# A change to a kernel

A Trainium2 kernel in raw Bass. Each change is traced through the code before it is run; then its result is given, and at the end why.

## The inputs

From the reference program:

~~~python
D_MODEL = 1024
BATCH = 1
SEQ = 512
DEPTH = 1
DEC_BATCH = 8
DEC_SEQ = 4
PAST_LEN = 2048
PAGE_SIZE = 128
CONV_W = D_MODEL // 2
CONV_K = 3
HEAD_DIM = 64
N_HEADS = (D_MODEL // 2) // HEAD_DIM
N_KV = 2
GROUP = N_HEADS // N_KV
ATT_W = N_HEADS * HEAD_DIM
KV_W = N_KV * HEAD_DIM
WINDOW = 128
Q_BLOCK = WINDOW
ATT_SCALE = HEAD_DIM ** -0.5
N_BRANCH = 2
IN_W = 3 * CONV_W + ATT_W + 2 * KV_W + N_BRANCH * D_MODEL
N_EXPERTS = 32
TOP_K = 4
D_FF = D_MODEL
SWIGLU_ALPHA = 1.702
SWIGLU_LIMIT = 7.0
MOE_BLOCK = 128
PLE_DIM = 256
RMS_EPS = 1e-5
kernel_name = "hybrid_gated_conv_swa_moe_step"
_drawn_inputs = setup_inputs
def setup_inputs(seed: int = 0) -> dict:
    key = jax.random.key(seed)
    ks = jax.random.split(key, 32)
    f32 = jnp.float32
    wb = min(WINDOW, PAST_LEN)
    nrm = lambda k, shape, s: jax.random.normal(k, shape, f32) * s
    gain = lambda k, shape: 1.0 + 0.01 * jax.random.normal(k, shape, f32)
    return {
        "x_prompt": nrm(ks[0], (BATCH, SEQ, D_MODEL), 1.0),
        "x_sample": nrm(ks[1], (DEC_BATCH, DEC_SEQ, D_MODEL), 1.0),
        "state_conv": nrm(ks[2], (DEPTH, DEC_BATCH, CONV_K - 1, CONV_W), 0.5),
        "cache_k": nrm(ks[3], (DEPTH, DEC_BATCH, wb, N_KV, HEAD_DIM), 1.0),
        "cache_v": nrm(ks[4], (DEPTH, DEC_BATCH, wb, N_KV, HEAD_DIM), 1.0),
        "p_prompt": nrm(ks[5], (DEPTH, BATCH, SEQ, PLE_DIM), 1.0),
        "p_sample": nrm(ks[6], (DEPTH, DEC_BATCH, DEC_SEQ, PLE_DIM), 1.0),
        "g_mix": gain(ks[7], (DEPTH, D_MODEL)),
        "w_in": nrm(ks[8], (DEPTH, D_MODEL, IN_W), D_MODEL ** -0.5),
        "conv_w": nrm(ks[9], (DEPTH, CONV_K, CONV_W), CONV_K ** -0.5),
        "sinks": nrm(ks[10], (DEPTH, N_HEADS), 0.5),
        "w_branch": nrm(ks[11], (DEPTH, N_BRANCH, CONV_W, D_MODEL), CONV_W ** -0.5),
        "w_out": nrm(ks[12], (DEPTH, D_MODEL, D_MODEL), D_MODEL ** -0.5),
        "g_ffn": gain(ks[13], (DEPTH, D_MODEL)),
        "w_router": nrm(ks[14], (DEPTH, D_MODEL, N_EXPERTS), D_MODEL ** -0.5),
        "b_router": nrm(ks[15], (DEPTH, N_EXPERTS), 0.01),
        "w_up": nrm(ks[16], (DEPTH, N_EXPERTS, D_MODEL, 2 * D_FF), D_MODEL ** -0.5),
        "b_up": nrm(ks[17], (DEPTH, N_EXPERTS, 2 * D_FF), 0.01),
        "w_down": nrm(ks[18], (DEPTH, N_EXPERTS, D_FF, D_MODEL), D_FF ** -0.5),
        "b_down": nrm(ks[19], (DEPTH, N_EXPERTS, D_MODEL), 0.01),
        "g_ple": gain(ks[20], (DEPTH, D_MODEL)),
        "w_ple_gate": nrm(ks[21], (DEPTH, D_MODEL, D_MODEL), D_MODEL ** -0.5),
        "w_ple": nrm(ks[22], (DEPTH, PLE_DIM, D_MODEL), PLE_DIM ** -0.5),
        "g_final": gain(ks[23], (D_MODEL,)),
    }
def setup_inputs(seed=0):
    import zlib
    import numpy as np
    out = dict(_drawn_inputs(seed))
    spreads = {}
    factors = {'b_up': 8.0, 'b_down': 8.0, 'g_ple': 200.0, 'g_final': 196.224}
    for name, (base, spread) in spreads.items():
        noise = np.random.default_rng([zlib.crc32(name.encode()), seed]).standard_normal(out[name].shape)
        drawn = base * np.exp(spread * noise) if base else spread * noise
        out[name] = __import__('jax').numpy.asarray(drawn.astype(out[name].dtype))
    for name, factor in factors.items():
        out[name] = (out[name] * factor).astype(out[name].dtype)
    return out
~~~

## The kernel

This version passes the check below. Parts that the changes do not touch are left out, as marked.

~~~python
from contextlib import ExitStack
import numpy as np
import concourse.bass as bass
from concourse import mybir
F32 = mybir.dt.float32
F32R = mybir.dt.float32r
I32 = mybir.dt.int32
U32 = mybir.dt.uint32
ALU = mybir.AluOpType
ACT = mybir.ActivationFunctionType
AX_X = mybir.AxisListType.X
P = 128
D = 1024
KT = D // P
SEQ = 512
NSEQ, TDEC = 8, 4
TS = NSEQ * TDEC
T = SEQ + TS
NT = 5
ROWS = [P, P, P, P, TS]
HALF = T // 2
CW = 512
CT = CW // P
NH, NKV, HD = 8, 2, 64
GRP = NH // NKV
WIN = 128
SCALE = HD ** -0.5
# ... lines 28 to 31 left out
ALPHA, LIMIT = 1.702, 7.0
SLOPE = [2.0 ** (-8.0 * (h + 1) / NH) for h in range(NH)]
CH = 2048
PP_SLOT = [0, 1, 3, 0, 1]
RAW_MIX, RAW = 4, 6
SPL_MIX, SPL = 2, 3
Z_CHUNKS = 9
# ... lines 39 to 42 left out
UPC, DNC = 8, 4
# ... lines 44 to 54 left out
def build(nc, A, O):
    with ExitStack() as ctx:
        def sem(name):
            return ctx.enter_context(nc.semaphore(name))
        SB0 = (nc.sbuf_base + 31) // 32 * 32
        nc.alloc_sbuf_tensor("slab", [P, 212800 // 4], F32)
        def at(name, shape, dt, off):
            n = int(np.prod(shape[1:])) * 4
            assert off + n <= 212800, (name, off + n)
            return nc.alloc_sbuf_tensor_at(name, shape, dt, offset=SB0 + off)
        CB = CH * 4
        raw = [at(f"raw{s}", [P, CH], F32, (s if s < 4 else s + 4) * CB) for s in range(RAW)]
        wh = [at(f"wh{s}", [P, CH], F32R, (4 + s if s < 2 else 10) * CB) for s in range(SPL)]
        wl = [at(f"wl{s}", [P, CH], F32R, (6 + s if s < 2 else 11) * CB) for s in range(SPL)]
        XA, XB = 8 * CB, 10 * CB
# ... lines 70 to 73 left out
        aTh = at("aTh", [P, KT, T], F32R, R0)
        aTl = at("aTl", [P, KT, T], F32R, R0 + KT * T * 4)
        yTh = at("yTh", [P, 2 * CT, T], F32R, R1)
        yTl = at("yTl", [P, 2 * CT, T], F32R, R1 + KT * T * 4)
        xin = at("xin", [P, NT, D], F32, R1)
# ... lines 79 to 84 left out
        Ss = at("Ss", [P, 2, 160], F32, XB + 4096)
# ... lines 86 to 90 left out
        PT = at("PT", [P, 2 * NH, P], F32, XA + 8192)
# ... lines 92 to 97 stand in the diff
        vrow = at("vrow", [P, NT, P], F32, off); off += (NT * P * 4 + 31) // 32 * 32
        qbd = at("qbd", [P, NSEQ, 2 * NSEQ * 2], F32, off); off += (NSEQ * 32 * 4 + 31) // 32 * 32
        off = max(off, R2 + 2 * KT * T * 4)
        cst = at("cst", [P, CT, 18], F32, off); off += (CT * 18 * 4 + 31) // 32 * 32
# ... lines 102 to 114 left out
        off = R0 + 20480
# ... lines 116 to 126 left out
        before = at("before", [P, NT, NEXP], F32, off); off += (NT * NEXP * 4 + 31) // 32 * 32
# ... lines 128 to 159 left out
        off = RC
        def small(name, shape, dt=F32):
            nonlocal off
            t = at(name, shape, dt, off)
            off += (int(np.prod(shape[1:])) * 4 + 31) // 32 * 32
            return t
        ident = small("ident", [P, P])
        negd = small("negd", [P, 256])
# ... lines 168 to 174 stand in the diff
        std = small("std", [P, 8])
        rinv = small("rinv", [P, 8])
        mx = small("mx", [P, NH])
        mm = small("mm", [P, NH])
        negm = small("negm", [P, NH])
        esi = small("esi", [P, NH])
        es = small("es", [P, NH])
        den = small("den", [P, NH])
        rden = small("rden", [P, NH])
        V = small("V", [P, NT, 3])
        dsp = small("dsp", [P, 3])
        padr = small("padr", [P, 2])
# ... lines 187 to 205 left out
        ps = nc.alloc_psum_tensor("ps", [P, 8, 512], F32)
        def slot2(s):
            return ps[:, 2 * s:2 * s + 2, :].rearrange("p b n -> p (b n)")
        m_dram = nc.dram_tensor("m_rows", (ROWS_DUMP, D), F32, kind="Internal").ap()
        h_dram = nc.dram_tensor("h_rows", (ROWS_DUMP, D), F32, kind="Internal").ap()
        bs_dram = nc.dram_tensor("bias_parts", (NEXP, 2, 3 * D), F32, kind="Internal").ap()
        landed = [sem(f"landed{s}") for s in range(RAW)]
        rounded = sem("rounded")
# ... lines 214 to 220 stand in the diff
        st_in = sem("st_in")
# ... lines 222 to 224 left out
        ss_done = sem("ss_done")
        std_done = sem("std_done")
        rinv_done = sem("rinv_done")
        xn_done = sem("xn_done")
        tr_done = sem("tr_done")
        th_done = sem("th_done")
        tl_done = sem("tl_done")
        pre_pe = sem("pre_pe")
        pre_act = sem("pre_act")
        pre_dve = sem("pre_dve")
        zev_act = sem("zev_act")
        zev_dve = sem("zev_dve")
        zero_done = sem("zero_done")
        conv_step = sem("conv_step")
        yc_h = sem("yc_h")
        yc_l = sem("yc_l")
        cst_done = sem("cst_done")
        cst_tr = sem("cst_tr")
        crow_done = sem("crow_done")
        at_sc = sem("at_sc")
        at_dv = sem("at_dv")
        at_ex = sem("at_ex")
# ... lines 247 to 251 left out
        at_yl = sem("at_yl")
# ... lines 253 to 257 left out
        mg_step = sem("mg_step")
# ... lines 259 to 324 left out
            return used[s] + 1 + (1 if m >= 6 else 0)
# ... lines 326 to 339 stand in the diff
            sp.dma_start(vc[:], A["cache_v"][0].rearrange("n w g d -> w n (g d)")).then_inc(vc_in, 16)
            sp.dma_start(strow[:], A["state_conv"][0].rearrange("n j c -> (n j) c")).then_inc(st_in, 16)
            for src, dst in (("cache_k", "k_sample"), ("cache_v", "v_sample")):
# ... lines 343 to 429 left out
            for l in range(DNC):
                sp.wait_ge(split_done, NM + 12 * nb - 4 + l - RAW + 1)
                sp.dma_start(raw[l % RAW][:].rearrange("p (j n) -> p j n", j=2),
                             w_dn[bass.ds(e_prev, 1), l].rearrange("e p j n -> (e p) j n")).then_inc(landed[l % RAW], 16)
            for g in range(PLE_CHUNKS):
                s = (4 + g) % RAW
# ... lines 436 to 442 stand in the diff
                src = h_dram[P * i:P * i + ROWS[i]]
                sp.dma_start(hrow[0:ROWS[i], i, :], src).then_inc(hb_in[i], 16)
# ... lines 445 to 455 left out
        def _(pool):
            nc.gpsimd.memset(upP[:, :, 0:2], 0.0).then_inc(zero_done, 1)
            nc.gpsimd.memset(qbd[:], 0.0).then_inc(zero_done, 1)
            nc.gpsimd.memset(one2f[:], 1.0).then_inc(zero_done, 1)
            nc.gpsimd.memset(q[:], 0.0).then_inc(q_zero, 1)
# ... lines 461 to 467 stand in the diff
                nc.gpsimd.tensor_copy(V[:, :, 2:3], gate[:, :, bass.ds(e, 1)]).then_inc(sel_step, 1)
# ... lines 469 to 528 left out
        def _(act):
# ... lines 530 to 532 left out
            def round_mix(c):
                if c >= SPL_MIX:
                    act.wait_ge(tiles_done, tiles_after(c - SPL_MIX))
                round_chunk(c % RAW_MIX, c % SPL_MIX, 16 * mix_uses(c))
            def round_wo(g):
# ... lines 538 to 542 left out
                else:
# ... lines 544 to 569 stand in the diff
            nc.scalar.activation(one2[:], one2f[:], ACT.Copy).then_inc(b_rnd, 1)
# ... lines 571 to 574 left out
            def z_copy(n):
                act.wait_ge(tiles_done, n + 1)
                src = slot2(n % 2).rearrange("p (b n) -> p b n", b=2)[:, :, 0:HALF]
# ... lines 578 to 588 left out
            def exps(n):
                lo = WIN if n == 0 else 0
                act.wait_ge(at_dv, 6 * n + 5)
                for h in range(NH):
# ... lines 593 to 604 stand in the diff
            for c in range(3):
                z_copy(2 * c)
                z_copy(2 * c + 1)
                if c == 1:
                    act.wait_ge(pre_pe, 3)
                    nc.scalar.activation(vrow[:, 0:4, :].rearrange("p i n -> p (i n)"), ps[:, 4, :], ACT.Copy)
                    nc.scalar.activation(vrow[0:TS, 4, :], ps[0:TS, 5, 0:P], ACT.Copy).then_inc(pre_act, 1)
# ... lines 612 to 645 stand in the diff
            act.wait_ge(at_pv, 5)
            nc.scalar.activation(yTh[:, CT:2 * CT, SEQ:T].rearrange("p j (n t) -> p j n t", t=TDEC),
                                 ps[:, 7, 0:P].rearrange("p (n j t) -> p j n t", n=NSEQ, t=TDEC), ACT.Copy).then_inc(at_yh, 1)
# ... lines 649 to 769 left out
# ... lines 770 to 776 stand in the diff
# ... lines 777 to 828 left out
        def _(dve):
# ... lines 830 to 833 left out
            def split_mix(c):
                split(c + 1, c % RAW_MIX, c % SPL_MIX)
            def split_wo(g):
                c = Z_CHUNKS + BR_CHUNKS + g
# ... lines 838 to 861 stand in the diff
            nc.vector.tensor_copy(upS[:, :, :, 0:2], ps[:, 4, 0:64].rearrange("p (c n j) -> p c n j", c=CT, j=2))\
              .then_inc(pre_dve, 1)
            def soft_a(n):
                lo = WIN if n == 0 else 0
# ... lines 866 to 883 left out
            def soft_b(n):
                lo = WIN if n == 0 else 0
                dve.wait_ge(at_ex, n + 1)
                nc.vector.tensor_tensor(den[:], den[:], es[:], ALU.add).then_inc(conv_step, 1)
                steps[0] += 1
                dve.wait_ge(conv_step, steps[0])
                nc.vector.reciprocal(rden[:], den[:]).then_inc(conv_step, 1)
                steps[0] += 1
                dve.wait_ge(conv_step, steps[0])
# ... lines 893 to 909 stand in the diff
                if n < 14:
                    c = n - 10
                    dve.wait_ge(zev_act, 6 + c + 1)
                    nc.vector.tensor_tensor(upP[:, c, 2:2 + HALF], src[:, 0, :], upP[:, c, 2:2 + HALF], ALU.mult)
                    nc.vector.tensor_tensor(upP[:, c, 2 + HALF:], src[:, 1, 0:SEQ - HALF], upP[:, c, 2 + HALF:], ALU.mult)
                    nc.vector.tensor_tensor(upS[:, c, :, 2:6],
                                            src[:, 1, SEQ - HALF:HALF].rearrange("p (n t) -> p n t", t=TDEC),
# ... lines 917 to 948 stand in the diff
            dve.wait_ge(zev_act, 6)
            dve.wait_ge(zero_done, 3)
            for g in range(2):
                ins = nc.vector.tensor_copy(
                    qbd[HD * g:HD * g + HD, :, 16 * g:16 * g + 16].rearrange("p n (j t) -> p j n t", t=TDEC),
# ... lines 954 to 987 stand in the diff
              .then_inc(at_dv, 1)
            dve.wait_ge(at_dv, 25)
            nc.vector.tensor_reduce(mx[:, 0:2], Ss[:], AX_X, ALU.max).then_inc(at_dv, 1)
# ... lines 991 to 996 left out
            dve.wait_ge(at_dv, 29)
            nc.vector.reciprocal(rden[:, 0:2], den[:, 0:2]).then_inc(at_dv, 1)
            dve.wait_ge(at_dv, 30)
# ... lines 1000 to 1010 stand in the diff
                                    yTh[:, CT:2 * CT, SEQ:T].bitcast(F32).rearrange("p j (n t) -> p j n t", t=TDEC),
                                    ALU.subtract).then_inc(at_yl, 1)
            for dp in range(PAIRS):
# ... lines 1014 to 1019 left out
                for u in range(2):
# ... lines 1021 to 1023 left out
                    for r in range(2):
                        src = slot2(2 * u + r).rearrange("p (b n) -> p b n", b=2)[:, :, 0:HALF]
# ... lines 1026 to 1047 left out
            def add_out(i):
                r = ROWS[i]
                dve.wait_ge(tiles_done, TB - NT + i + 1)
# ... lines 1051 to 1059 stand in the diff
                r, b = ROWS[i], R0S + ROUT * i
                dve.wait_ge(lg_mm, i + 1)
                nc.vector.tensor_tensor(lg[0:r, i, :], ps[0:r, 6 + i % 2, 0:NEXP], brt[0:r, :], ALU.add)\
# ... lines 1063 to 1126 left out
            nc.vector.tensor_scalar(tabN[:, 1:2], ps[0:1, 3, 64:65], float(NEXP - PEEL), None, ALU.add).then_inc(tab_done, 1)
            def split_pro(m):
# ... lines 1129 to 1135 stand in the diff
            def clamp(i, hf, up_done):
# ... lines 1137 to 1139 left out
                src = ps[:, 2 * hf:2 * hf + 2, :].rearrange("p b (n t) -> p (b n) t", t=2)
# ... lines 1141 to 1152 left out
            def act_low(i):
                dve.wait_ge(ah_done, i + 1)
                nc.vector.tensor_tensor(acTl[:].rearrange("p k n -> p (k n)"), slot2(3),
                                        acTh[:].bitcast(F32).rearrange("p k n -> p (k n)"), ALU.subtract).then_inc(al_done, 1)
            TB8 = TB + UPC
# ... lines 1158 to 1169 stand in the diff
            def body(i, first):
                for l in range(BLK):
# ... lines 1172 to 1176 left out
                        swiglu(i - 1, 1)
# ... lines 1178 to 1184 stand in the diff
            body(2, False)
# ... lines 1186 to 1191 left out
            split_body(nb, 1)
# ... lines 1193 to 1199 stand in the diff
            split_body(nb, 3)
            def split_ple(g, hi, lo):
# ... lines 1202 to 1246 left out
        def _(pe):
# ... lines 1248 to 1252 left out
            def transpose_tiles(src, k, slot, width):
                for i in range(NT):
# ... lines 1255 to 1267 stand in the diff
            ins.then_inc(pre_pe, 1)
            pe.wait_ge(ck_in, 16)
# ... lines 1270 to 1281 stand in the diff
                        lh, ll = w_h[:, k, P * u:P * u + P], w_l[:, k, P * u:P * u + P]
                        for w, a in ((lh, aTh), (lh, aTl), (ll, aTh)):
                            for b in range(2):
                                ins = mmul(out[:, 512 * b:512 * b + HALF], w, a[:, k, HALF * b:HALF * b + HALF],
                                           start=(k == 0 and a is aTh and w is lh),
                                           stop=(k == KT - 1 and w is ll), skip_group_check=False)
                    ins.then_inc(tiles_done, 1)
            def slot_of(c, u):
                if c < Z_CHUNKS:
                    return (2 * c + u) % 2
                return 2 * ((c - Z_CHUNKS) % 3) + u
            def z_free(c):
# ... lines 1294 to 1300 stand in the diff
                        pe.wait_ge(zev_dve, n - 10 + 1)
                return wait
            def scores(n):
                if n == 0:
                    pe.wait_ge(zev_act, 6)
                    pe.wait_ge(pre_act, 3)
                else:
                    pe.wait_ge(at_yl, n)
                lo = WIN if n == 0 else 0
                for h in range(NH):
                    g, j = h // GRP, h % GRP
                    ins = mmul(ps[:, 4 + h // 2, 256 * (h % 2) + lo:256 * (h % 2) + 256],
# ... lines 1313 to 1319 stand in the diff
                    for kt in range(lo, 2):
# ... lines 1321 to 1326 stand in the diff
                    for j in range(GRP):
                        h = GRP * g + j
                        for kt in range(lo, 2):
                            ins = mmul(ps[HD * g:HD * g + HD, 4, P * j:P * j + P],
                                       vrow[:, n - 1 + kt, HD * g:HD * g + HD], PT[:, 2 * h + kt, :],
                                       start=(kt == lo), stop=(kt == 1))
                ins.then_inc(at_pv, 1)
            def sample_scores():
                pe.wait_ge(at_yl, 4)
                pe.wait_ge(qbd_done, 1)
                for n in range(NSEQ):
                    a, r = n // 4, 32 * (n % 4)
                    mmul(ps[r:r + 32, 4, 160 * a:160 * a + P], qbd[:, n, :], ksT[:, n, :], start=True, stop=True)
# ... lines 1340 to 1351 stand in the diff
                    a = n // 4
                    for g in range(NKV):
                        out = ps[HD * g:HD * g + HD, 7, 16 * n:16 * n + 16]
                        col = slice(32 * (n % 4) + 16 * g, 32 * (n % 4) + 16 * g + 16)
                        mmul(out, vc[:, n, HD * g:HD * g + HD], PsT[:, a, col], start=True, stop=False)
                        ins = mmul(out, vrow[0:TS, 4, HD * g:HD * g + HD], PsN[:, a, col], start=False, stop=True)
                ins.then_inc(at_pv, 1)
            def new_rows():
# ... lines 1360 to 1366 left out
                nc.tensor.transpose(ps[0:TS, 5, 2 * P:3 * P], kvT[:, 0, SEQ:T], ident[:]).then_inc(pre_pe, 1)
            project(0, z_free(0))
# ... lines 1369 to 1389 stand in the diff
                ins = nc.tensor.transpose(ps[0:18, 4, P * c:P * c + P], cst[:, c, :], ident[:])
# ... lines 1391 to 1408 stand in the diff
                    pe.wait_ge(at_yl, 5)
# ... lines 1410 to 1576 left out
            for l in range(DNC):
# ... lines 1578 to 1584 stand in the diff
                r = ROWS[i]
                if i >= 3:
                    pe.wait_ge(pp_ev, i - 2)
                for n in range(2):
                    for k in range(2):
                        tok, col = slice(P * i, P * i + r), slice(512 * n, 512 * n + 512)
# ... lines 1591 to 1631 left out
def kernel(**inputs):
    import concourse.bacc as bacc
    from concourse.bass_utils import run_bass_kernel_spmd
# ... lines 1635 to 1641 stand in the diff
    rng = np.arange(256)
# ... lines 1643 to 1646 left out
    for dp in range(PAIRS):
# ... lines 1648 to 1650 left out
    arrays["w_mix"] = np.ascontiguousarray(np.stack(mix))
# ... lines 1652 to 1658 stand in the diff
    nc = bacc.Bacc("TRN2", target_bir_lowering=False, num_devices=1)
    A = {n: nc.dram_tensor(n, v.shape, mybir.dt.from_np(v.dtype), kind="ExternalInput").ap() for n, v in arrays.items()}
# ... lines 1661 to 1664 left out
def constants():
# ... lines 1666 to 1668 left out
    negd = np.where((dist >= 0) & (dist < WIN), -dist, -1e30)
    s4, h, t = p[:, 0] // 32, p[:, 0] % 32 // TDEC, p[:, 0] % TDEC
    slope = np.array(SLOPE)[h] / SCALE
    bias = np.full((P, 2, 160), -1e30)
# ... lines 1673 to 1678 left out
    tok = np.zeros((P, NT, 3))
# ... lines 1680 to 1692 left out
~~~

## The check

Each version is built for the chip and then run in the instruction-level simulator with its race detector on. The run must end, and the outputs must be finite and agree with the reference within bounds. A version can fail by a data race, a semaphore race, a deadlock, NaN or inf, wrong values, a read of memory that it has not written, or a refusal by the build. The simulator fills memory that was never written with NaN and refuses most reads of bytes that still belong to an earlier tile. The race detector takes semaphore waits and drains, with what follows from them, as order. Queue order serves between TensorE's matmuls and transposes, except in the row-tile case below; on another engine it does not order a compute instruction's write after an earlier compute instruction's read, whatever the distance. It also counts as data races, when nothing orders them, two engines on one PSUM bank and 32-partition quadrant, reads included; two matmuls from different row tiles of one tiling mode into one bank and quadrant; and two Pool instructions in which different Q7 cores both read or both write the same 16 partitions, the cores being counted from each operand's start partition. A wait on an engine's compute instruction covers its earlier compute instructions. Most reads of SBUF or PSUM bytes last written under another tensor's name are refused, padding included.

## Change 1, to the kernel above

~~~diff
--- before.py
+++ after.py
@@ -92,6 +92,7 @@
         off = R2
         upP = at("upP", [P, CT, SEQ + 2], F32, off); off += (CT * (SEQ + 2) * 4 + 31) // 32 * 32
         upS = at("upS", [P, CT, NSEQ, TDEC + 2], F32, off); off += (CT * NSEQ * 6 * 4 + 31) // 32 * 32
+        gmix = at("gmix", [P, D], F32, off)
         cv = at("cv", [P, CT, T], F32, off); off += (CT * T * 4 + 31) // 32 * 32
         qT = at("qT", [P, CT, T], F32, off); off += (CT * T * 4 + 31) // 32 * 32
         kvT = at("kvT", [P, 2, T], F32, off); off += (2 * T * 4 + 31) // 32 * 32
@@ -168,7 +169,6 @@
         biass = small("biass", [P, 2, 160])
         sinkb = small("sinkb", [P, NH])
         sinks_s = small("sinks_s", [P, 1])
-        gcols = small("gcols", [P, KT])
         cwT = small("cwT", [P, 3, CT])
         epsb = small("epsb", [P, 1])
         ss = small("ss", [P, 8])
@@ -214,7 +214,8 @@
         split_done = sem("split_done")
         tiles_done = sem("tiles_done")
         c_in = sem("c_in")
-        x_in = sem("x_in")
+        x_in = [sem(f"x_in{i}") for i in range(NT)]
+        g_in = sem("g_in")
         br_in = sem("br_in")
         ck_in = sem("ck_in")
         vc_in = sem("vc_in")
@@ -326,14 +327,20 @@
         used_body = [used[s] + (2 if s >= 4 else 1) for s in range(RAW)]
         @block.sync
         def _(sp):
-            sp.dma_start(xin[:, 0:4, :], A["x_prompt"][0].rearrange("(i p) d -> p i d", p=P)).then_inc(x_in, 16)
-            sp.dma_start(xin[0:TS, 4, :], A["x_sample"].rearrange("n t d -> (n t) d")).then_inc(x_in, 16)
-            for t, n in ((ident, "c_ident"), (negd, "c_negd"), (biass, "c_biass"), (sinks_s, "sink_rows"),
-                         (gcols, "g_cols"), (cwT, "conv_cols"), (padr, "c_pad"), (V, "c_tok")):
+            for i in range(NT):
+                src = A["x_prompt"][0, P * i:P * i + P] if i < 4 else A["x_sample"].rearrange("n t d -> (n t) d")
+                sp.dma_start(xin[0:ROWS[i], i, :], src).then_inc(x_in[i], 16)
+                if i == 0:
+                    sp.dma_start(gmix[:], A["g_mix"].broadcast_to([P, D])).then_inc(g_in, 16)
+                    sp.dma_start(ident[:], A["c_ident"]).then_inc(g_in, 16)
+                if i == 3:
+                    sp.dma_start(raw[0][:], A["w_mix"][0]).then_inc(landed[0], 16)
+            for c in range(1, RAW_MIX):
+                sp.dma_start(raw[c][:], A["w_mix"][c]).then_inc(landed[c], 16)
+            for t, n in ((negd, "c_negd"), (biass, "c_biass"), (sinks_s, "sink_rows"),
+                         (cwT, "conv_cols"), (padr, "c_pad"), (V, "c_tok")):
                 sp.dma_start(t[:], A[n]).then_inc(c_in, 16)
             sp.dma_start(sinkb[:], A["sinks"].broadcast_to([P, NH])).then_inc(c_in, 16)
-            for c in range(RAW_MIX):
-                sp.dma_start(raw[c][:], A["w_mix"][c]).then_inc(landed[c], 16)
             sp.dma_start(brow[:, 0:2 * FF], A["b_up"][0]).then_inc(br_in, 16)
             sp.dma_start(brow[:, 2 * FF:], A["b_down"][0]).then_inc(br_in, 16)
             sp.dma_start(ckrow[:], A["cache_k"][0].rearrange("n w g d -> w n (g d)")).then_inc(ck_in, 16)
@@ -436,7 +443,7 @@
                 sp.wait_ge(split_done, NM + 12 * nb + g - RAW + 1)
                 sp.dma_start(raw[s][:], A["w_ple_chunks"][g]).then_inc(landed[s], 16)
             sp.dma_start(gple[:], A["g_ple"].broadcast_to([P, D])).then_inc(gf_in, 16)
-            sp.wait_ge(tr_done, KT + 2)
+            sp.wait_ge(tr_done, NT + 2)
             sp.dma_start(gfin[:], A["g_final"].rearrange("(a d) -> a d", a=1).broadcast_to([P, D])).then_inc(gf_in, 16)
             sp.wait_ge(scattered, 16 * nb)
             for i in range(NT):
@@ -461,7 +468,7 @@
             nc.gpsimd.memset(unit[:], 1.0).then_inc(q_zero, 1)
             pool.wait_ge(q_zero, 2)
             pool.wait_ge(io_in, 16)
-            pool.wait_ge(c_in, 16 * 9)
+            pool.wait_ge(c_in, 16 * 7)
             def select(b, e, base):
                 nc.gpsimd.tensor_copy(rcol[:].unsqueeze(2), rankm[:, :, bass.ds(e, 1)]).then_inc(sel_step, 1)
                 nc.gpsimd.tensor_copy(islice[:], iota[:, bass.ds(base, P)]).then_inc(sel_step, 1)
@@ -544,26 +551,30 @@
                     act.wait_ge(mg_l, KT)
                 act.wait_ge(landed[c % RAW_MIX], 16 * mix_uses(c))
                 nc.scalar.activation(wo_h[g][:], raw[c % RAW_MIX][:], ACT.Copy).then_inc(rounded, 1)
-            def norm_stats(n, src, rows_ready):
-                for i in range(NT):
-                    if i:
-                        act.wait_ge(ss_done, NT * n + i)
-                    nc.scalar.activation(slot2(3)[0:ROWS[i], :], src[0:ROWS[i], i, :], ACT.Square,
-                                         accum_out=ss[0:ROWS[i], i:i + 1]).then_inc(ss_done, 1)
-                act.wait_ge(ss_done, NT * (n + 1))
-                nc.scalar.activation(std[:, 0:4], ss[:, 0:4], ACT.Sqrt, scale=1.0 / D, bias=epsb[:, 0:1]).then_inc(std_done, 1)
-                nc.scalar.activation(std[0:TS, 4:5], ss[0:TS, 4:5], ACT.Sqrt, scale=1.0 / D, bias=epsb[0:TS, 0:1])\
+            def x_stat(i):
+                r = ROWS[i]
+                act.wait_ge(x_in[i], 16)
+                if i:
+                    act.wait_ge(ss_done, i)
+                nc.scalar.activation(slot2(3)[0:r, :], xin[0:r, i, :], ACT.Square, accum_out=ss[0:r, i:i + 1])\
+                  .then_inc(ss_done, 1)
+                act.wait_ge(ss_done, i + 1)
+                nc.scalar.activation(std[0:r, i:i + 1], ss[0:r, i:i + 1], ACT.Sqrt, scale=1.0 / D, bias=epsb[0:r, 0:1])\
                   .then_inc(std_done, 1)
-            act.wait_ge(x_in, 32)
+            def x_high(i):
+                act.wait_ge(tr_done, i + 1)
+                r = ROWS[i]
+                nc.scalar.activation(aTh[:, :, P * i:P * i + r],
+                                     slot2(i % 3)[:, 0:KT * r].rearrange("p (k n) -> p k n", k=KT), ACT.Copy)\
+                  .then_inc(th_done, 1)
             act.wait_ge(pre_dve, 1)
-            norm_stats(0, xin, lambda i: None)
+            x_stat(0)
+            for i in range(1, NT):
+                x_stat(i)
+                x_high(i - 1)
             round_mix(0)
+            x_high(NT - 1)
             round_mix(1)
-            act.wait_ge(c_in, 16 * 9)
-            for k in range(KT):
-                act.wait_ge(tr_done, k + 1)
-                nc.scalar.activation(aTh[:, k, :], slot2(k % 4)[:, 0:T], ACT.Identity, scale=gcols[:, k:k + 1])\
-                  .then_inc(th_done, 1)
             act.wait_ge(br_in, 32)
             nc.scalar.activation(bhi[:], brow[:], ACT.Copy).then_inc(b_rnd, 1)
             act.wait_ge(zero_done, 3)
@@ -593,12 +604,13 @@
                     nc.scalar.activation(S[:, h, lo:], S[:, h, lo:], ACT.Exp, bias=negm[:, h:h + 1], scale=SCALE,
                                          accum_out=den[:, h:h + 1])
                 nc.scalar.activation(es[:], esi[:], ACT.Exp).then_inc(at_ex, 1)
-            def att_rest(n):
+            def probs(n):
                 act.wait_ge(at_tr, n + 1)
                 lo = 1 if n == 0 else 0
                 nc.scalar.activation(PT[:, 0:8, :].rearrange("p (h k) q -> p h k q", k=2)[:, :, lo:, :],
                                      ps[:, 4:6, :].rearrange("p b (h k q) -> p (b h) k q", k=2, q=P)[:, :, lo:, :],
                                      ACT.Copy).then_inc(at_ea, 1)
+            def mixed(n):
                 act.wait_ge(at_pv, n + 1)
                 nc.scalar.activation(yTh[:, CT:2 * CT, P * n:P * n + P],
                                      ps[:, 4, :].rearrange("p (j q) -> p j q", j=CT), ACT.Copy).then_inc(at_yh, 1)
@@ -612,34 +624,36 @@
                     nc.scalar.activation(krow[:, 0, :], ps[:, 5, P:2 * P], ACT.Copy)
                     nc.scalar.activation(krow[0:TS, 1, :], ps[0:TS, 5, 2 * P:3 * P], ACT.Copy).then_inc(pre_act, 1)
                 round_mix(c + 2)
+            exps(0)
             z_copy(6)
             z_copy(7)
             round_mix(5)
-            exps(0)
+            probs(0)
             z_copy(8)
+            mixed(0)
+            exps(1)
             z_copy(9)
             round_mix(6)
-            att_rest(0)
-            exps(1)
+            probs(1)
             round_mix(7)
-            att_rest(1)
+            mixed(1)
             exps(2)
             round_mix(8)
-            att_rest(2)
+            probs(2)
+            mixed(2)
             exps(3)
+            round_mix(9)
+            probs(3)
+            round_mix(10)
+            mixed(3)
             for c in range(CT):
                 act.wait_ge(zev_dve, CT + c + 1)
                 nc.scalar.activation(yTh[:, c, :], cv[:, c, :], ACT.Copy).then_inc(yc_h, 1)
-                if c == 1:
-                    round_mix(9)
-                    att_rest(3)
-                    act.wait_ge(at_dv, 6 * 4 + 4)
-                    for a in range(2):
-                        nc.scalar.activation(Ss[:, a, :], Ss[:, a, :], ACT.Exp, bias=negm[:, a:a + 1], scale=SCALE,
-                                             accum_out=den[:, a:a + 1])
-                        nc.scalar.activation(es[:, a:a + 1], negm[:, a:a + 1], ACT.Exp, bias=sinks_s[:, 0:1])\
-                          .then_inc(at_ex, 1)
-            round_mix(10)
+            act.wait_ge(at_dv, 6 * 4 + 4)
+            for a in range(2):
+                nc.scalar.activation(Ss[:, a, :], Ss[:, a, :], ACT.Exp, bias=negm[:, a:a + 1], scale=SCALE,
+                                     accum_out=den[:, a:a + 1])
+                nc.scalar.activation(es[:, a:a + 1], negm[:, a:a + 1], ACT.Exp, bias=sinks_s[:, 0:1]).then_inc(at_ex, 1)
             act.wait_ge(at_tr, 5)
             nc.scalar.activation(PsT[:].rearrange("p a n -> p (a n)"), ps[:, 5, 0:2 * P], ACT.Copy)
             nc.scalar.activation(PsN[:].rearrange("p a n -> p (a n)"), ps[0:TS, 6, 0:2 * P], ACT.Copy).then_inc(at_ea, 1)
@@ -770,7 +784,7 @@
             act.wait_ge(scattered, 16 * nb - 32)
             y_copy(q[:, 2, 1:2], TB + 12 * nb - 4)
             for k in range(2):
-                act.wait_ge(tr_done, KT + k + 1)
+                act.wait_ge(tr_done, NT + k + 1)
                 nc.scalar.activation(pTh[:, k, :], slot2(k)[:, 0:T], ACT.Copy).then_inc(th_done, 1)
             ah_copy(nb - 1)
             round_body(nb, 3)
@@ -838,24 +852,27 @@
                 dve.wait_ge(rounded, c + 1)
                 nc.vector.tensor_tensor(wo_l[g][:], raw[c % RAW_MIX][:], wo_h[g][:].bitcast(F32), ALU.subtract)\
                   .then_inc(split_done, 1)
-            def rinvs(n):
-                dve.wait_ge(std_done, 2 * n + 2)
-                nc.vector.reciprocal(rinv[:, 0:4], std[:, 0:4]).then_inc(rinv_done, 1)
-                nc.vector.reciprocal(rinv[0:TS, 4:5], std[0:TS, 4:5]).then_inc(rinv_done, 1)
-                dve.wait_ge(rinv_done, 2 * n + 2)
+            def x_rows(i):
+                r = ROWS[i]
+                dve.wait_ge(std_done, i + 1)
+                nc.vector.reciprocal(rinv[0:r, i:i + 1], std[0:r, i:i + 1]).then_inc(rinv_done, 1)
+                dve.wait_ge(rinv_done, i + 1)
+                nc.vector.scalar_tensor_tensor(out=xin[0:r, i, :], in0=xin[0:r, i, :], scalar=rinv[0:r, i:i + 1],
+                                               in1=gmix[0:r, :], op0=ALU.mult, op1=ALU.mult).then_inc(xn_done, 1)
+            def x_low(i):
+                dve.wait_ge(th_done, i + 1)
+                tok = slice(P * i, P * i + ROWS[i])
+                nc.vector.tensor_tensor(aTl[:, :, tok], slot2(i % 3)[:, 0:KT * ROWS[i]].rearrange("p (k n) -> p k n", k=KT),
+                                        aTh[:, :, tok].bitcast(F32), ALU.subtract).then_inc(tl_done, 1)
             nc.vector.memset(epsb[:], EPS).then_inc(pre_dve, 1)
-            rinvs(0)
-            for i in range(NT):
-                r = ROWS[i]
-                nc.vector.tensor_scalar(xin[0:r, i, :], xin[0:r, i, :], rinv[0:r, i:i + 1], None, ALU.mult).then_inc(xn_done, 1)
+            dve.wait_ge(g_in, 32)
+            x_rows(0)
+            for i in range(1, NT):
+                x_rows(i)
+                x_low(i - 1)
             split_mix(0)
+            x_low(NT - 1)
             split_mix(1)
-            dve.wait_ge(c_in, 16 * 9)
-            for k in range(KT):
-                dve.wait_ge(th_done, k + 1)
-                nc.vector.scalar_tensor_tensor(out=aTl[:, k, :], in0=slot2(k % 4)[:, 0:T], scalar=gcols[:, k:k + 1],
-                                               in1=aTh[:, k, :].bitcast(F32), op0=ALU.mult, op1=ALU.subtract)\
-                  .then_inc(tl_done, 1)
             dve.wait_ge(b_rnd, 1)
             nc.vector.tensor_tensor(blo[:], brow[:], bhi[:].bitcast(F32), ALU.subtract).then_inc(b_spl, 1)
             dve.wait_ge(pre_pe, 1)
@@ -893,17 +910,18 @@
                 for h in range(NH):
                     ins = nc.vector.tensor_scalar(S[:, h, lo:], S[:, h, lo:], rden[:, h:h + 1], None, ALU.mult)
                 ins.then_inc(at_dv, 1)
-            def att_rest(n):
+            def probs(n):
                 dve.wait_ge(at_tr, n + 1)
                 lo = 1 if n == 0 else 0
                 nc.vector.tensor_copy(PT[:, 8:16, :].rearrange("p (h k) q -> p h k q", k=2)[:, :, lo:, :],
                                       ps[:, 6:8, :].rearrange("p b (h k q) -> p (b h) k q", k=2, q=P)[:, :, lo:, :])\
                   .then_inc(at_ed, 1)
+            def mixed(n):
                 dve.wait_ge(at_yh, n + 1)
                 nc.vector.tensor_tensor(yTl[:, CT:2 * CT, P * n:P * n + P],
                                         ps[:, 4, :].rearrange("p (j q) -> p j q", j=CT),
                                         yTh[:, CT:2 * CT, P * n:P * n + P].bitcast(F32), ALU.subtract).then_inc(at_yl, 1)
-            steps = [0]
+            steps, conv_done = [0], []
             def z_mult(n):
                 dve.wait_ge(tiles_done, n + 1)
                 src = slot2(n % 2).rearrange("p (b n) -> p b n", b=2)[:, :, 0:HALF]
@@ -917,32 +935,33 @@
                                             upS[:, c, :, 2:6], ALU.mult).then_inc(zev_dve, 1)
                 else:
                     c = n - 14
-                    if c == 0:
-                        dve.wait_ge(conv_step, steps[0])
+                    dve.wait_ge(conv_step, conv_done[c])
                     v = cv[:, c, :].rearrange("p (b n) -> p b n", b=2)
                     nc.vector.tensor_tensor(v, src, v, ALU.mult).then_inc(zev_dve, 1)
-            def conv():
-                dve.wait_ge(zev_dve, CT)
-                dve.wait_ge(zero_done, 3)
-                dve.wait_ge(pre_dve, 2)
+            def conv(c):
+                dve.wait_ge(zev_dve, c + 1)
+                if c == 0:
+                    dve.wait_ge(zero_done, 3)
+                    dve.wait_ge(pre_dve, 2)
+                cp, cs = cv[:, c, 0:SEQ], cv[:, c, SEQ:T].rearrange("p (n t) -> p n t", t=TDEC)
                 for j in range(3):
                     if j:
                         dve.wait_ge(conv_step, steps[0])
-                    for c in range(CT):
-                        cp, cs = cv[:, c, 0:SEQ], cv[:, c, SEQ:T].rearrange("p (n t) -> p n t", t=TDEC)
-                        w = cwT[:, j, c:c + 1]
-                        up, us = upP[:, c, j:j + SEQ], upS[:, c, :, j:j + TDEC]
-                        if j == 0:
-                            nc.vector.tensor_scalar(cp, up, w, None, ALU.mult)
-                            ins = nc.vector.tensor_scalar(cs, us, w, None, ALU.mult)
-                        else:
-                            nc.vector.scalar_tensor_tensor(out=cp, in0=up, scalar=w, in1=cp, op0=ALU.mult, op1=ALU.add)
-                            ins = nc.vector.scalar_tensor_tensor(out=cs, in0=us, scalar=w, in1=cs, op0=ALU.mult, op1=ALU.add)
-                    ins.then_inc(conv_step, 1)
+                    w = cwT[:, j, c:c + 1]
+                    up, us = upP[:, c, j:j + SEQ], upS[:, c, :, j:j + TDEC]
+                    if j == 0:
+                        nc.vector.tensor_scalar(cp, up, w, None, ALU.mult)
+                        nc.vector.tensor_scalar(cs, us, w, None, ALU.mult).then_inc(conv_step, 1)
+                    else:
+                        nc.vector.scalar_tensor_tensor(out=cp, in0=up, scalar=w, in1=cp, op0=ALU.mult, op1=ALU.add)
+                        nc.vector.scalar_tensor_tensor(out=cs, in0=us, scalar=w, in1=cs, op0=ALU.mult, op1=ALU.add)\
+                          .then_inc(conv_step, 1)
                     steps[0] += 1
-                nc.vector.tensor_copy(cst[:, :, 0:2], upP[:, :, SEQ:SEQ + 2])
-                nc.vector.tensor_copy(cst[:, :, 2:18].rearrange("p c (n j) -> p c n j", j=2), upS[:, :, :, 4:6])\
-                  .then_inc(cst_done, 1)
+                conv_done.append(steps[0])
+                if c == CT - 1:
+                    nc.vector.tensor_copy(cst[:, :, 0:2], upP[:, :, SEQ:SEQ + 2])
+                    nc.vector.tensor_copy(cst[:, :, 2:18].rearrange("p c (n j) -> p c n j", j=2), upS[:, :, :, 4:6])\
+                      .then_inc(cst_done, 1)
             split_mix(2)
             split_mix(3)
             split_mix(4)
@@ -954,34 +973,42 @@
                     qT[HD * g:HD * g + HD, :, SEQ:T].rearrange("p j (n t) -> p j n t", t=TDEC))
             ins.then_inc(qbd_done, 1)
             soft_a(0)
+            soft_b(0)
             split_mix(5)
-            soft_b(0)
-            split_mix(6)
-            att_rest(0)
+            probs(0)
+            mixed(0)
             soft_a(1)
             soft_b(1)
             z_mult(10)
+            conv(0)
+            probs(1)
+            split_mix(6)
             z_mult(11)
             split_mix(7)
-            att_rest(1)
+            conv(1)
+            mixed(1)
             soft_a(2)
+            z_mult(12)
+            conv(2)
             soft_b(2)
-            z_mult(12)
             z_mult(13)
             split_mix(8)
-            att_rest(2)
-            conv()
+            conv(3)
+            probs(2)
+            z_mult(14)
+            mixed(2)
             soft_a(3)
+            z_mult(15)
             soft_b(3)
-            z_mult(14)
-            z_mult(15)
+            split_mix(9)
+            z_mult(16)
+            probs(3)
+            split_mix(10)
+            z_mult(17)
+            mixed(3)
             def yc_low(c):
                 dve.wait_ge(yc_h, c + 1)
                 nc.vector.tensor_tensor(yTl[:, c, :], cv[:, c, :], yTh[:, c, :].bitcast(F32), ALU.subtract).then_inc(yc_l, 1)
-            yc_low(0)
-            yc_low(1)
-            split_mix(9)
-            att_rest(3)
             dve.wait_ge(at_sc, 5)
             dve.wait_ge(at_yl, 4)
             nc.vector.tensor_tensor(Ss[:], ps[:, 4, 0:320].rearrange("p (a n) -> p a n", a=2), biass[:], ALU.add)\
@@ -1000,11 +1027,8 @@
             for a in range(2):
                 ins = nc.vector.tensor_scalar(Ss[:, a, :], Ss[:, a, :], rden[:, a:a + 1], None, ALU.mult)
             ins.then_inc(at_dv, 1)
-            z_mult(16)
-            z_mult(17)
-            yc_low(2)
-            yc_low(3)
-            split_mix(10)
+            for c in range(CT):
+                yc_low(c)
             dve.wait_ge(at_yh, 5)
             nc.vector.tensor_tensor(yTl[:, CT:2 * CT, SEQ:T].rearrange("p j (n t) -> p j n t", t=TDEC),
                                     ps[:, 7, 0:P].rearrange("p (n j t) -> p j n t", n=NSEQ, t=TDEC),
@@ -1051,9 +1075,9 @@
                 nc.vector.tensor_tensor(hrow[0:r, i, :], slot2(i % 2)[0:r, :], hrow[0:r, i, :], ALU.add).then_inc(wo_ev, 1)
             def m_rows(i):
                 r = ROWS[i]
-                dve.wait_ge(std_done, 2 + i + 1)
+                dve.wait_ge(std_done, NT + i + 1)
                 nc.vector.reciprocal(rinv[0:r, i:i + 1], std[0:r, i:i + 1]).then_inc(rinv_done, 1)
-                dve.wait_ge(rinv_done, 2 + i + 1)
+                dve.wait_ge(rinv_done, NT + i + 1)
                 nc.vector.scalar_tensor_tensor(out=mrow[0:r, i, :], in0=hrow[0:r, i, :], scalar=rinv[0:r, i:i + 1],
                                                in1=gffn[0:r, :], op0=ALU.mult, op1=ALU.mult).then_inc(m_done, 1)
             def route(i):
@@ -1129,7 +1153,7 @@
                 split(NM + m + 1, pro_slot(m), (m + 1) % SPL)
             def split_body(i, l):
                 split(NM + 12 * i - 4 + l + 1, l % RAW, l % SPL)
-            def x_low(b):
+            def rows_low(b):
                 dve.wait_ge(xh_done, b + 1)
                 nc.vector.tensor_tensor(xTl[:].rearrange("p k n -> p (k n)"), slot2(3),
                                         xTh[:].bitcast(F32).rearrange("p k n -> p (k n)"), ALU.subtract).then_inc(xl_done, 1)
@@ -1158,12 +1182,12 @@
             split_pro(0)
             split_pro(1)
             split_pro(2)
-            x_low(0)
+            rows_low(0)
             for m in range(3, 8):
                 split_pro(m)
             split_body(1, 0)
             split_body(1, 1)
-            x_low(1)
+            rows_low(1)
             clamp(0, 0, TB8)
             split_body(1, 2)
             clamp(0, 1, TB8)
@@ -1178,7 +1202,7 @@
                     if l == 6:
                         act_low(i - 1)
                     if l == 10:
-                        x_low(i + 1)
+                        rows_low(i + 1)
                         clamp(i, 0, TB + 12 * i + 4)
                 clamp(i, 1, TB + 12 * i + 4)
             body(1, True)
@@ -1193,7 +1217,7 @@
             swiglu(nb - 1, 1)
             split_body(nb, 2)
             for k in range(2):
-                dve.wait_ge(th_done, KT + k + 1)
+                dve.wait_ge(th_done, NT + k + 1)
                 nc.vector.tensor_tensor(pTl[:, k, :], slot2(k)[:, 0:T], pTh[:, k, :].bitcast(F32), ALU.subtract)\
                   .then_inc(tl_done, 1)
             act_low(nb - 1)
@@ -1255,13 +1279,16 @@
                     r = ROWS[i]
                     ins = nc.tensor.transpose(slot2(slot)[:, P * i:P * i + r], src[0:r, i, P * k:P * k + P], ident[0:r, 0:r])
                 return ins
-            pe.wait_ge(c_in, 16 * 9)
-            pe.wait_ge(xn_done, NT)
-            for k in range(KT):
-                if k >= 4:
-                    pe.wait_ge(tl_done, k - 3)
-                transpose_tiles(xin, k, k % 4, T).then_inc(tr_done, 1)
-            pe.wait_ge(tl_done, KT)
+            pe.wait_ge(g_in, 32)
+            for i in range(NT):
+                r = ROWS[i]
+                pe.wait_ge(xn_done, i + 1)
+                if i >= 3:
+                    pe.wait_ge(tl_done, i - 2)
+                for k in range(KT):
+                    ins = nc.tensor.transpose(slot2(i % 3)[:, r * k:r * k + r], xin[0:r, i, P * k:P * k + P], ident[0:r, 0:r])
+                ins.then_inc(tr_done, 1)
+            pe.wait_ge(tl_done, NT)
             pe.wait_ge(st_in, 16)
             for c in range(CT):
                 ins = nc.tensor.transpose(ps[:, 4, 16 * c:16 * c + 16], strow[:, P * c:P * c + P], ident[0:16, 0:16])
@@ -1270,12 +1297,12 @@
             for n in range(NSEQ):
                 ins = nc.tensor.transpose(ps[:, 5 + n // 4, P * (n % 4):P * (n % 4) + P], ckrow[:, n, :], ident[:])
             ins.then_inc(pre_pe, 1)
-            def project(c, slots, lhs_off=0):
+            def project(c, slots, tiles=(0, 1)):
                 pe.wait_ge(split_done, c + 1)
                 s = c % SPL_MIX
                 w_h = wh[s][:].rearrange("p (k n) -> p k n", k=KT)
                 w_l = wl[s][:].rearrange("p (k n) -> p k n", k=KT)
-                for u in range(2):
+                for u in tiles:
                     slots(u)
                     out = slot2(slot_of(c, u))
                     for k in range(KT):
@@ -1294,7 +1321,7 @@
                 def wait(u):
                     n = 2 * c + u - 2
                     if n < 0:
-                        pe.wait_ge(tl_done, KT)
+                        pe.wait_ge(tl_done, NT)
                     elif n < 10:
                         pe.wait_ge(zev_act, n + 1)
                     else:
@@ -1313,7 +1340,7 @@
                                qT[HD * g:HD * g + HD, j, P * n:P * n + P],
                                kvT[HD * g:HD * g + HD, 0, P * (n - 1) + lo:P * (n + 1)], start=True, stop=True)
                 ins.then_inc(at_sc, 1)
-            def values(n):
+            def turn(n):
                 pe.wait_ge(at_dv, 6 * n + 6)
                 lo = 1 if n == 0 else 0
                 for h in range(NH):
@@ -1321,6 +1348,8 @@
                         ins = nc.tensor.transpose(ps[:, 4 + h // 2, 256 * (h % 2) + P * kt:256 * (h % 2) + P * kt + P],
                                                   S[:, h, P * kt:P * kt + P], ident[:])
                 ins.then_inc(at_tr, 1)
+            def values(n):
+                lo = 1 if n == 0 else 0
                 pe.wait_ge(at_ea, n + 1)
                 pe.wait_ge(at_ed, n + 1)
                 for g in range(NKV):
@@ -1340,12 +1369,13 @@
                     ins = mmul(ps[r:r + 32, 4, 160 * a + P:160 * a + 160], qbd[:, n, :], kvT[:, 0, SEQ:T],
                                start=True, stop=True)
                 ins.then_inc(at_sc, 1)
-            def sample_values():
+            def sample_turn():
                 pe.wait_ge(at_dv, 31)
                 for a in range(2):
                     nc.tensor.transpose(ps[:, 5, P * a:P * a + P], Ss[:, a, 0:P], ident[:])
                     ins = nc.tensor.transpose(ps[0:TS, 6, P * a:P * a + P], Ss[:, a, P:160], ident[:])
                 ins.then_inc(at_tr, 1)
+            def sample_values():
                 pe.wait_ge(at_ea, 5)
                 pe.wait_ge(vc_in, 16)
                 for n in range(NSEQ):
@@ -1369,21 +1399,32 @@
             project(1, z_free(1))
             new_rows()
             project(2, z_free(2))
-            project(3, z_free(3))
-            scores(0)
-            project(4, z_free(4))
-            values(0)
-            scores(1)
-            project(5, z_free(5))
-            values(1)
-            scores(2)
-            project(6, z_free(6))
-            values(2)
-            scores(3)
-            project(7, z_free(7))
-            values(3)
+            def half(n):
+                project(n // 2, z_free(n // 2), (n % 2,))
+            n = 6
+            for b in range(4):
+                scores(b)
+                half(n)
+                half(n + 1)
+                turn(b)
+                half(n + 2)
+                values(b)
+                n += 3
             sample_scores()
-            project(8, z_free(8))
+            c = Z_CHUNKS
+            def gate_free(dp, r):
+                def wait(u):
+                    if dp == 0:
+                        pe.wait_ge(zev_dve, 2 * CT)
+                        if r == 1:
+                            pe.wait_ge(at_yl, 5)
+                            pe.wait_ge(crow_done, 1)
+                    else:
+                        pe.wait_ge(mg_step, 3 * (2 * dp - 2 + r) + 3)
+                return wait
+            project(c, gate_free(0, 0), (0,))
+            sample_turn()
+            project(c, gate_free(0, 0), (1,))
             sample_values()
             pe.wait_ge(cst_done, 1)
             for c in range(CT):
@@ -1391,18 +1432,9 @@
             ins.then_inc(cst_tr, 1)
             for dp in range(PAIRS):
                 c = Z_CHUNKS + 3 * dp
-                def gate_free(r):
-                    def wait(u):
-                        if dp == 0:
-                            pe.wait_ge(zev_dve, 2 * CT)
-                            if r == 1:
-                                pe.wait_ge(at_yl, 5)
-                                pe.wait_ge(crow_done, 1)
-                        else:
-                            pe.wait_ge(mg_step, 3 * (2 * dp - 2 + r) + 3)
-                    return wait
-                project(c, gate_free(0))
-                project(c + 1, gate_free(1))
+                if dp > 0:
+                    project(c, gate_free(dp, 0))
+                project(c + 1, gate_free(dp, 1))
                 pe.wait_ge(split_done, c + 3)
                 if dp == 0:
                     pe.wait_ge(yc_l, CT)
@@ -1578,7 +1610,7 @@
                 pe.wait_ge(split_done, NM + 12 * nb - 4 + l + 1)
                 down_chunk(l, l % SPL)
             pe.wait_ge(split_done, NM + 12 * nb + 1)
-            pe.wait_ge(tl_done, KT + 2)
+            pe.wait_ge(tl_done, NT + 2)
             w_h = wh[1][:].rearrange("p (k n) -> p k n", k=2)
             w_l = wl[1][:].rearrange("p (k n) -> p k n", k=2)
             for i in range(NT):
@@ -1635,7 +1667,7 @@
     a = {k: np.asarray(v) for k, v in inputs.items()}
     arrays = {k: np.ascontiguousarray(a[k]) for k in (
         "x_prompt", "x_sample", "state_conv", "cache_k", "cache_v", "p_prompt", "p_sample", "sinks", "g_ffn",
-        "g_ple", "w_router", "b_router", "w_up", "b_up", "w_down", "b_down", "g_final")}
+        "g_mix", "g_ple", "w_router", "b_router", "w_up", "b_up", "w_down", "b_down", "g_final")}
     w_in, w_br, w_out = a["w_in"][0], a["w_branch"][0], a["w_out"][0]
     head = np.arange(NH * HD).reshape(NKV, GRP, HD).transpose(1, 0, 2).reshape(-1)
     q0, k0, g0 = 3 * CW, 3 * CW + NH * HD, 3 * CW + NH * HD + 2 * NKV * HD
@@ -1652,7 +1684,6 @@
     ple = [a["w_ple"][0].reshape(2, P, D).transpose(1, 0, 2).reshape(P, CH)]
     ple += [chunk(a["w_ple_gate"][0], 256 * g + rng) for g in range(4)]
     arrays["w_ple_chunks"] = np.ascontiguousarray(np.stack(ple))
-    arrays["g_cols"] = np.ascontiguousarray(a["g_mix"][0].reshape(KT, P).T)
     arrays["conv_cols"] = np.ascontiguousarray(a["conv_w"][0].reshape(3, CT, P).transpose(2, 0, 1))
     arrays["sink_rows"] = np.ascontiguousarray(np.tile(np.repeat(a["sinks"][0], TDEC), 4)[:, None])
     arrays |= constants()
~~~

### Trace

1. The hunks in order.
- Layout: `gmix` [P, 1024] F32 at `off` in R2 without advancing `off`, so it lies under `cv`. `gcols` goes.
- Semaphores: `x_in` becomes five, `g_in` is new.
- SP: five `xin` loads, `gmix` and `ident` on `g_in`, `raw[0..3]` earlier, then six constants and `sinkb` on `c_in`. The wait on `tr_done` becomes NT + 2.
- Pool: `c_in` wait becomes 16*7.
- ACT: per-tile `x_stat`/`x_high`; the `x_in` and `c_in` waits go; `att_rest` splits into `probs`/`mixed`; queue reordered.
- DVE: per-tile `x_rows`/`x_low`; the `c_in` wait goes; `conv(c)` per column; queue reordered; `rows_low` renamed.
- PE: `c_in` wait becomes `g_in` 32; transposes per tile; projections in halves; `turn`/`values` split; `gate_free` hoisted.
- Host: `g_mix` passed, `g_cols` gone.

2. `gmix` under `cv`. 4096 bytes against `cv`'s 4*544*4 = 8704, so it does not reach past `cv`. Is `gmix` read after `cv` is written? The reads are in `x_rows(0..4)`, each followed by `xn_done`. PE waits `xn_done` up to 5 before its transposes and thus before any `tiles_done`. `cv` is written in `conv(0)`, after `zev_dve` 1, which follows `tiles_done` 11. The chain orders it. The offset after `upP` (8224) and `upS` (768) stays a multiple of 32. Closed.

3. Per-tile norm. `x_stat(i)` waits `x_in[i]` 16, writes banks 6 and 7 via `slot2(3)`, increments `ss_done` to i+1, waits it, and increments `std_done` to i+1. `epsb` is covered by `pre_dve` 1. `x_rows(i)` waits `std_done` i+1 and `rinv_done` i+1, and is behind `g_in` 32 for `gmix`. Its write to `xin` follows ACT's read through `std_done`. The tail tile uses 32 rows in each operand.

4. PSUM slots of the transposes. Tile i goes to `slot2(i % 3)`, banks 0 to 5, and ACT's Square stays in 6 and 7. Tile 3 reuses slot 0 after `tl_done` 1, tile 4 reuses slot 1 after `tl_done` 2. Each 128-column output stays inside a bank: k=3 ends at 512, k=4 starts at 512. For the tail r=32, 8*32 = 256 columns. `x_high(i)` waits `tr_done` i+1, `x_low(i)` waits `th_done` i+1, so the two readers of one bank never overlap. Tile i against tile i-1 uses different banks. The x_low/x_high interleave has no cycle: `x_low(0)` needs only `x_high(0)`, which needs `tr_done` 1, which needs `xn_done` 1.

5. Counts downstream. `tr_done`, `th_done`, `tl_done` end at NT instead of KT, and the printed later waits say NT + 2, NT + k + 1, NT + 2. `std_done` and `rinv_done` moved from 2 to 5, with `m_rows` at NT + i + 1. `ss_done` is 5 as before. These agree.

6. Attention order, followed for a cycle. ACT `exps(0)` precedes `z_copy(6)`; PE issues `scores(0)`, halves 6 and 7, `turn(0)` (needs `at_dv` 6, from `soft_b(0)`, which needs `at_ex` 1). Half 8 needs tile 6 drained by `z_copy(6)`, reachable. ACT `round_mix(5)` needs 8 tiles, which are issued. DVE `split_mix(5)`, then `probs(0)`, feed `values(0)`. Band 1: half 10 needs `split_done` 6, met by `split_mix(5)`; `z_mult(10)` needs tile 11, issued before `turn(1)`; half 11 needs `z_copy(9)`; `round_mix(6)` needs 10 tiles. Band 2: half 14 needs `split_done` 8 (`split_mix(7)`) and `z_mult(12)`, which precedes `soft_b(2)`; `split_mix(8)` needs 14 tiles, issued. Band 3: half 16 needs `z_mult(14)`, placed before `mixed(2)`; half 17 needs `z_mult(15)`; `split_mix(10)` needs 18 tiles, issued before `values(3)`. No cycle appears.

7. `conv(c)` and `conv_done`. The append happens per column before `z_mult(14)`, which reads `conv_done[0]`. Each `conv_step` wait is for the latest total on DVE, so nothing between shifts it. `cst` copies follow `zev_dve` 4. Gate slots: `project(9)` takes slots 0 and 1, behind `zev_dve` 8, while sample attention is in banks 4 to 7. No overlap.

8. The `c_in` waits. Before the change ACT, DVE and PE each waited `c_in` 16*9, and those waits covered `negd`, `biass`, `sinkb`, `sinks_s`, `cwT`, `padr`, `V` as well as `ident` and `gcols`. After it the printed waits are Pool's alone: `pool.wait_ge(c_in, 16 * 7)`. PE's replacement is on `g_in`, which counts `gmix` and `ident`. Does another edge reach DVE and ACT? DVE reads `w = cwT[:, j, c:c + 1]` in `conv(0)`, behind `zev_dve` 1, `zero_done` 3 and `pre_dve` 2. `zero_done` comes from Pool memsets placed ahead of Pool's `c_in` wait. `pre_dve` 2 rests on `pre_pe` 1, thus `st_in` and `tl_done`. `zev_dve` leads back through `tiles_done` to `split_done` and `landed`. None passes through `c_in`.

9. Does a later DMA on the same queue cover it? ACT waits `br_in` 32, and DVE follows through `b_rnd`; those loads are issued after the `c_in` loads. The Trainium skill's DMA page says completion is not FIFO per issuing engine and that a later k = 1 DMA's semaphore says nothing about an earlier k = 16 DMA's other 15 engines. So the load of `cwT` and its read in `conv` stand unordered.

10. The same gap elsewhere. DVE adds `biass[:]` to the sample scores behind `at_sc` 5 and `at_yl` 4; neither carries `c_in`. ACT uses `bias=sinks_s[:, 0:1]` behind `at_dv` 28, whose chain holds no `c_in` either. `soft_a`'s body is left out. An unchanged wait there for 16*9 would exceed the new total of 112 and never pass, but no printed line shows one.

11. Weighing. In time the small constants land long before `conv(0)`, so values would likely be right and memory written. The detector goes by semaphore order, though, and `cwT`, `biass` and `sinks_s` are written by DMA and read by DVE and ACT with no edge between. The reordered attention and the slot rotation hold. The forecast is a data race between a constant load and its first reader.

Verdict before the run: it fails with a data race (chance of passing: 10 in 100).

### Result

The version passed the check.

## Why change 1 passed

A near version deadlocked:

~~~text
DeadlockException: Deadlock detected!
simulate(): machine quiescent with 39 timeline(s) still parked — deadlock:
  core 0 I-1330: parked on SemWait { wait: SyncWait { sync_type: semaphore, id: 108, ant_name: Some("tiles_done"), wait_mode: sem_ge_imm, wait_value: Some(16), wait_reg: None }, receive_overhead_ns: 4 }
  core 0 I-2171: parked on SemWait { wait: SyncWait { sync_type: semaphore, id: 149, ant_name: Some("at_yh"), wait_mode: sem_ge_imm, wait_value: Some(3), wait_reg: None }, receive_overhead_ns: 7 }
[cut]
~~~

From that version to this one:

~~~diff
--- before.py
+++ after.py
@@ -635,11 +635,15 @@
             z_copy(9)
             round_mix(6)
-            for n in range(1, 4):
-                probs(n)
-                if n < 3:
-                    round_mix(5 + 2 * n)
-                    mixed(n)
-                    exps(n + 1)
-                    round_mix(6 + 2 * n)
+            probs(1)
+            round_mix(7)
+            mixed(1)
+            exps(2)
+            round_mix(8)
+            probs(2)
+            mixed(2)
+            exps(3)
+            round_mix(9)
+            probs(3)
+            round_mix(10)
             mixed(3)
             for c in range(CT):
@@ -994,8 +998,8 @@
             z_mult(14)
             mixed(2)
-            split_mix(9)
             soft_a(3)
             z_mult(15)
             soft_b(3)
+            split_mix(9)
             z_mult(16)
             probs(3)
~~~

The easiest place to break is the turn from band 2 to band 3. `scores(3)` begins with `pe.wait_ge(at_yl, n)`, so it needs DVE's `mixed(2)`. That needs `at_yh` 3 from ACT's `mixed(2)`. Tile 16 is `half(15)`, which PE issues after `scores(3)`.

In the near version the loop's n = 2 trip put `round_mix(9)` between `probs(2)` and `mixed(2)`. `round_mix(9)` waits for the tiles of chunk 7, 16 of them. ACT therefore waited on `half(15)`, PE on `at_yl` 3, DVE on `at_yh` 3, and ACT's own `mixed(2)` stood behind the wait. The message shows two of these: `tiles_done` 16 and `at_yh` 3. PE's place is read from the code, as its line is cut.

The passing ACT order is `probs(2)`, `mixed(2)`, `exps(3)`, `round_mix(9)`, which opens `scores(3)` first. DVE had to follow. Because `round_mix(9)` now stands behind `exps(3)`, which waits for `soft_a(3)`, the near version's `split_mix(9)` ahead of `soft_a(3)` would close a second cycle (not run). It now follows `soft_b(3)`.

The deciding rule comes from the code: each engine's list runs in order, so a wait blocks what stands behind it.

The trace in hindsight. Steps 9 to 11 went wrong. They took the missing `c_in` waits, which step 8 lists rightly, as a race on `cwT`, `biass` and `sinks_s`. Step 9 found the `br_in` loads, issued later on SP, with `act.wait_ge(br_in, 32)` passed to DVE by `b_rnd`, and rejected them on the skill page's non-FIFO completion.

The check's own statement, "A wait on an engine's compute instruction covers its earlier compute instructions", speaks of compute instructions and does not cover these loads. The `br_in` wait, passed to DVE by `b_rnd`, is likely what orders these reads in the detector, though the run does not name it. The skill page does not disagree here: its sentence is about a later k = 1 DMA, while the two `brow` loads have 32 rows, so k = 16, and it says that an SDMA engine's increment lands only after every earlier write from that engine. Step 10 also spoke of whole chains while `soft_a`'s body is unprinted.

Step 6 was right that there is no cycle, but never placed `round_mix(9)` or `split_mix(9)` against `mixed(2)`, `exps(3)` and `soft_a(3)`, the tightest spot. With `tiles_done` 16 meaning `half(15)`, behind `scores(3)`, the printed code shows it. Step 7's claim that each `conv_step` wait is for the latest total does not hold for `z_mult`, which waits for `conv_done[c]`, an earlier total; that total still covers `conv(c)`.

To carry over. When work is reordered across in-order engine lists, take each wait on a shared tile count, find what PE must issue before that tile, and check that no item it needs stands behind the waiting item. Before forecasting a race from removed DMA waits, look for a waited full count of a later DMA on the same queue whose SDMA engines include all of the earlier one's.
